# Start-up pipelining of the first weight and x loads and splits, a later bias-table matmul, and host-side repacking of x, T-set and rope arrays

A Trainium2 kernel in raw Bass, reviewed for correctness before it was run.

## The reference

~~~python
import math
import jax, jax.numpy as jnp
from jax import lax
import numpy as np
D_MODEL = 1024
BATCH = 1
SEQ = 2048
DEPTH = 2
CHUNK = 64
N_A_LAYERS = DEPTH // 2
N_B_LAYERS = DEPTH - N_A_LAYERS
RET_HEADS = D_MODEL // 256
RET_QK_DIM = D_MODEL // RET_HEADS
RET_V_DIM = 2 * D_MODEL // RET_HEADS
RET_WIDTH = RET_HEADS * RET_V_DIM
RET_IN = 2 * D_MODEL + 2 * RET_WIDTH
ROPE_BASE = 10000.0
SWA_HEADS = 16
SWA_KV_HEADS = 4
SWA_GROUP = SWA_HEADS // SWA_KV_HEADS
SWA_HEAD_DIM = D_MODEL // SWA_HEADS
SWA_WIDTH = SWA_HEADS * SWA_HEAD_DIM
SWA_IN = 2 * SWA_WIDTH
KV_WIDTH = 2 * SWA_KV_HEADS * SWA_HEAD_DIM
WINDOW = 128
WINDOW_CHUNKS = WINDOW // CHUNK
BAND = WINDOW_CHUNKS * CHUNK
REL_BUCKETS = 32
REL_MAX_DIST = 128
DN_ALPHA = (2 * DEPTH) ** 0.25
DN_BETA = (8 * DEPTH) ** -0.25
LN_EPS = 1e-5
GN_EPS = 1e-5
NEG_INF = -1e30
kernel_name = "yoco_retention_swa_sink_hybrid"
def rope(t, pos):
    half = t.shape[-1] // 2
    freqs = ROPE_BASE ** (-jnp.arange(half, dtype=jnp.float32) / half)
    ang = pos[:, None].astype(jnp.float32) * freqs[None, :]
    cos = jnp.cos(ang)[None, :, None, :]
    sin = jnp.sin(ang)[None, :, None, :]
    t1, t2 = t[..., :half], t[..., half:]
    return jnp.concatenate([t1 * cos - t2 * sin, t1 * sin + t2 * cos], axis=-1)
def t5_bucket(rp):
    nb = REL_BUCKETS // 2
    max_exact = nb // 2
    n = jnp.abs(rp)
    large = max_exact + (jnp.log(jnp.maximum(n, 1).astype(jnp.float32) / max_exact)
                         / math.log(REL_MAX_DIST / max_exact) * (nb - max_exact)).astype(jnp.int32)
    large = jnp.minimum(large, nb - 1)
    return jnp.where(rp > 0, nb, 0) + jnp.where(n < max_exact, n, large)
def post_norm(res, out, g, b):
    z = DN_ALPHA * res.astype(jnp.float32) + out.astype(jnp.float32)
    mu = z.mean(-1, keepdims=True)
    var = jnp.square(z - mu).mean(-1, keepdims=True)
    z = (z - mu) * lax.rsqrt(var + LN_EPS) * g.astype(jnp.float32) + b.astype(jnp.float32)
    return z.astype(res.dtype)
def retention_layer(x, w_in, w_out, pos):
    bsz, s, _ = x.shape
    nc = s // CHUNK
    h = x @ w_in
    q, k, v, g = jnp.split(h, [D_MODEL, 2 * D_MODEL, 2 * D_MODEL + RET_WIDTH], axis=-1)
    q = rope(q.reshape(bsz, s, RET_HEADS, RET_QK_DIM).astype(jnp.float32), pos)
    k = rope(k.reshape(bsz, s, RET_HEADS, RET_QK_DIM).astype(jnp.float32), pos) * RET_QK_DIM ** -0.5
    v = v.reshape(bsz, s, RET_HEADS, RET_V_DIM).astype(jnp.float32)
    def chunks(t):
        return t.reshape(bsz, nc, CHUNK, RET_HEADS, -1).transpose(0, 3, 1, 2, 4)
    qc, kc, vc = chunks(q), chunks(k), chunks(v)
    log_g = jnp.log(1.0 - jnp.exp2(-5.0 - jnp.arange(RET_HEADS, dtype=jnp.float32)))
    idx = jnp.arange(CHUNK)
    diff = idx[:, None] - idx[None, :]
    dec = jnp.where(diff >= 0, jnp.exp(log_g[:, None, None] * jnp.maximum(diff, 0).astype(jnp.float32)), 0.0)
    att = jnp.einsum('bhncd,bhnmd->bhncm', qc, kc) * dec[None, :, None]
    inner = jnp.einsum('bhncm,bhnme->bhnce', att, vc)
    xi = jnp.exp(log_g[:, None] * (idx + 1).astype(jnp.float32))[None, :, :, None]
    zeta = jnp.exp(log_g[:, None] * (CHUNK - 1 - idx).astype(jnp.float32))[None, :, :, None]
    g_chunk = jnp.exp(log_g * CHUNK)[None, :, None, None]
    def step(state, inp):
        qn, kn, vn = inp
        cross = jnp.einsum('bhcd,bhde->bhce', qn, state) * xi
        state = state * g_chunk + jnp.einsum('bhcd,bhce->bhde', kn * zeta, vn)
        return state, cross
    init = jnp.zeros((bsz, RET_HEADS, RET_QK_DIM, RET_V_DIM), jnp.float32)
    _, cross = lax.scan(step, init, (qc.transpose(2, 0, 1, 3, 4), kc.transpose(2, 0, 1, 3, 4), vc.transpose(2, 0, 1, 3, 4)))
    r = inner + cross.transpose(1, 2, 0, 3, 4)
    mu = r.mean(-1, keepdims=True)
    var = jnp.square(r - mu).mean(-1, keepdims=True)
    r = (r - mu) * lax.rsqrt(var + GN_EPS)
    r = r.transpose(0, 2, 3, 1, 4).reshape(bsz, s, RET_WIDTH).astype(x.dtype)
    return (jax.nn.silu(g) * r) @ w_out
def band_chunks(t, nc):
    bsz = t.shape[0]
    tc = t.reshape(bsz, nc, CHUNK, SWA_KV_HEADS, SWA_HEAD_DIM)
    tp = jnp.pad(tc, ((0, 0), (WINDOW_CHUNKS - 1, 0), (0, 0), (0, 0), (0, 0)))
    return jnp.concatenate([tp[:, w:w + nc] for w in range(WINDOW_CHUNKS)], axis=2)
def swa_layer(x, w_in, w_out, sinks, k_band, v_band, bias, key_valid):
    bsz, s, _ = x.shape
    nc = s // CHUNK
    h = x @ w_in
    q, gate = jnp.split(h, 2, axis=-1)
    q = q.reshape(bsz, nc, CHUNK, SWA_KV_HEADS, SWA_GROUP, SWA_HEAD_DIM) * SWA_HEAD_DIM ** -0.5
    sc = jnp.einsum('bncvgd,bnkvd->bvgnck', q, k_band, preferred_element_type=jnp.float32)
    sc = sc + bias[None, :, :, None]
    sc = jnp.where(key_valid[:, None, :], sc, NEG_INF)
    sink = sinks.astype(jnp.float32).reshape(1, SWA_KV_HEADS, SWA_GROUP, 1, 1, 1)
    m = jnp.maximum(sc.max(-1, keepdims=True), sink)
    p = jnp.exp(sc - m)
    p = p / (p.sum(-1, keepdims=True) + jnp.exp(sink - m))
    o = jnp.einsum('bvgnck,bnkvd->bncvgd', p.astype(v_band.dtype), v_band)
    o = o.reshape(bsz, s, SWA_WIDTH)
    return (o * jax.nn.silu(gate)) @ w_out
def setup_inputs(seed: int = 0) -> dict:
    key = jax.random.key(seed)
    ks = jax.random.split(key, 10)
    x = jax.random.normal(ks[0], (BATCH, SEQ, D_MODEL), jnp.float32)
    ret_w_in = jax.random.normal(ks[1], (N_A_LAYERS, D_MODEL, RET_IN), jnp.float32) * D_MODEL ** -0.5
    ret_w_out = jax.random.normal(ks[2], (N_A_LAYERS, RET_WIDTH, D_MODEL), jnp.float32) * (RET_WIDTH ** -0.5 * DN_BETA)
    swa_w_in = jax.random.normal(ks[3], (N_B_LAYERS, D_MODEL, SWA_IN), jnp.float32) * D_MODEL ** -0.5
    swa_w_out = jax.random.normal(ks[4], (N_B_LAYERS, SWA_WIDTH, D_MODEL), jnp.float32) * (SWA_WIDTH ** -0.5 * DN_BETA)
    swa_w_kv = jax.random.normal(ks[5], (D_MODEL, KV_WIDTH), jnp.float32) * D_MODEL ** -0.5
    swa_sinks = jax.random.normal(ks[6], (N_B_LAYERS, SWA_HEADS), jnp.float32) * 0.5
    rel_bias_table = jax.random.normal(ks[7], (REL_BUCKETS, SWA_HEADS), jnp.float32) * 0.5
    ln_gain = 1.0 + 0.02 * jax.random.normal(ks[8], (DEPTH, D_MODEL), jnp.float32)
    ln_bias = 0.02 * jax.random.normal(ks[9], (DEPTH, D_MODEL), jnp.float32)
    return {"x": x, "ret_w_in": ret_w_in, "ret_w_out": ret_w_out, "swa_w_in": swa_w_in,
            "swa_w_out": swa_w_out, "swa_w_kv": swa_w_kv, "swa_sinks": swa_sinks,
            "rel_bias_table": rel_bias_table, "ln_gain": ln_gain, "ln_bias": ln_bias}
def reference(x, ret_w_in, ret_w_out, swa_w_in, swa_w_out, swa_w_kv, swa_sinks, rel_bias_table, ln_gain, ln_bias):
    bsz, s, _ = x.shape
    nc = s // CHUNK
    pos = jnp.arange(s)
    qi = jnp.arange(CHUNK)[:, None]
    kk = jnp.arange(BAND)[None, :]
    rel = kk - (WINDOW_CHUNKS - 1) * CHUNK - qi
    bias = rel_bias_table[t5_bucket(rel)].astype(jnp.float32)
    bias = bias.transpose(2, 0, 1).reshape(SWA_KV_HEADS, SWA_GROUP, CHUNK, BAND)
    key_chunk = jnp.arange(nc)[:, None] + jnp.arange(BAND)[None, :] // CHUNK - (WINDOW_CHUNKS - 1)
    key_valid = key_chunk >= 0
    k_band = v_band = None
    for i in range(DEPTH):
        if i < N_A_LAYERS:
            out = retention_layer(x, ret_w_in[i], ret_w_out[i], pos)
        else:
            if i == N_A_LAYERS:
                kv = x @ swa_w_kv
                k_sh, v_sh = jnp.split(kv, 2, axis=-1)
                k_band = band_chunks(k_sh.reshape(bsz, s, SWA_KV_HEADS, SWA_HEAD_DIM), nc)
                v_band = band_chunks(v_sh.reshape(bsz, s, SWA_KV_HEADS, SWA_HEAD_DIM), nc)
            j = i - N_A_LAYERS
            out = swa_layer(x, swa_w_in[j], swa_w_out[j], swa_sinks[j], k_band, v_band, bias, key_valid)
        x = post_norm(x, out, ln_gain[i], ln_bias[i])
    return x
_drawn_inputs = setup_inputs
def setup_inputs(seed=0):
    import zlib
    import numpy as np
    out = dict(_drawn_inputs(seed))
    spreads = {}
    factors = {'swa_sinks': 35.358, 'rel_bias_table': 4.176}
    for name, (base, spread) in spreads.items():
        noise = np.random.default_rng([zlib.crc32(name.encode()), seed]).standard_normal(out[name].shape)
        drawn = base * np.exp(spread * noise) if base else spread * noise
        out[name] = __import__('jax').numpy.asarray(drawn.astype(out[name].dtype))
    for name, factor in factors.items():
        out[name] = (out[name] * factor).astype(out[name].dtype)
    return out
~~~

## The kernel before

This version passed the check below.

Parts that the change does not touch are left out, as marked.

~~~python
from contextlib import ExitStack
import numpy as np
import concourse.bass as bass
from concourse import mybir
ALU = mybir.AluOpType
ACT = mybir.ActivationFunctionType
AX = mybir.AxisListType
F32 = mybir.dt.float32
F32R = mybir.dt.float32r
P = 128
D = 1024
SEQ = 2048
SB = 512
HT = SB // 2
NS = SEQ // SB
NT = SB // P
KD = D // P
RH, RQ, RV = 4, 256, 512
RW = RH * RV
CHUNK = 64
NCH = SB // CHUNK
HEADS, KVH, HD = 16, 4, 64
KVC = KVH * HD
BAND = 128
NREL = 192
BUCKETS, MAX_DIST = 32, 128
ALPHA = 4.0 ** 0.25
EPS = 1e-5
NEG_INF = -1e30
DECAY = [1.0 - 2.0 ** (-5 - h) for h in range(RH)]
STATE_DECAY = [float(d ** P) for d in DECAY]
VG_ORDER = ("P1", "P2", "P6", "P5", "P7", "P4", "P3")
OUT_ORDER = ("P1", "P2", "P6", "P5", "P7", "P3", "P4")
ORDER = {"vg": VG_ORDER, "ro": OUT_ORDER, "so": OUT_ORDER}
IN_X = ("P1", "P6", "P7", "P4")
OPENS = ("P1", "P2", "P5")
RAW_B = {"P1": (0, 0), "P2": (1, 0), "P3": (1, 1)}
T_INDEX = {"P6": 0, "P5": 1, "P4": 2, "P7": 3}
VG_SLOT = {"P1": 0, "P2": 2, "P6": 3, "P5": 4, "P7": 5, "P4": 6, "P3": 7}
RO_SLOT = {"P1": 0, "P2": 1, "P6": 2, "P5": 3, "P7": 0, "P3": 1, "P4": 2}
SO_SLOT = {"P1": 2, "P2": 1, "P6": 6, "P5": 4, "P7": 3, "P3": 7, "P4": 5}
PAIRS = []
# ... lines 43 to 51 left out
NP = len(PAIRS)
HEAD = 18
VG = 4
RO, KV = 72, 100
Q0, Q1, G0, G1, SO = 104, 108, 112, 116, 120
assert NP == 134
INC = [{"vg": 2, "ro": 2, "so": 2, "kv": (2, 1, 1, 2)[i]}.get(kind, 4) for kind, _, _, i in PAIRS]
CUM = [sum(INC[:p]) for p in range(NP + 1)]
# ... lines 60 to 69 left out
X_BANKS, Y_BANKS = 0, 1
FILLS = [[p for p, (_, _, q, i) in enumerate(PAIRS) if i == 0 and (q is None or (q in IN_X) == (c == X_BANKS))]
# ... lines 72 to 82 left out
HS, LS = 4, 5
AHEAD, LOAD_AHEAD = 3, 4
PLAIN = range(VG, VG + 8)
VACANT = range(VG + 8, HEAD)
PLAIN_BLOCKS = 2
def vacant(g):
    return g // NP < PLAIN_BLOCKS and g % NP in VACANT
REAL = [g for g in range(NS * NP) if not vacant(g)]
RING = {g: n for n, g in enumerate(REAL)}
# ... lines 92 to 101 left out
LOADED, SPLITS = [], []
# ... lines 103 to 107 left out
T_SETS = 28
RO_SET, SO_SET = 16, 24
T_PLAN = [(4, 4, 0, -1, 4, 4), (5, 0, 0, -1, 5, 5), (6, 1, 0, -1, 6, 6), (7, 2, 0, 1, 8, 8), (8, 3, 0, 2, 10, 10),
# ... lines 111 to 116 left out
T_BUF = {n: b for n, b, _, _, _, _ in T_PLAN}
T_RANK = {n: i + 1 for i, (n, _, _, _, _, _) in enumerate(T_PLAN)}
T_NTH = {n: [x[1] for x in T_PLAN[:T_RANK[n]]].count(b) for n, b, _, _, _, _ in T_PLAN}
T_LAST_EARLY = [n for n, buf, _, load, _, _ in T_PLAN if buf == 4 and load < RO][-1]
# ... lines 121 to 128 left out
UNITS = [(0, c) for c in range(NCH)] + [(1, c) for c in range(NCH)]
NU = len(UNITS)
NPR = NU // 2
VISITS = NPR + 3
def visit(p):
    return p - Q1 if 0 <= p - Q1 < VISITS else None
RO_PARTS = [("P1", 0), ("P1", 1), ("P2", 0), ("P2", 1), ("P6", 0), ("P6", 1), ("P5", 0), ("P5", 1),
            ("P7", 0), ("P7", 1), ("P3", 0), ("P3", 1), ("P4", 0), ("P4", 1)]
RO_SPLITS = {61: 0, 65: 1, 67: 2, 76: 3, 78: 4, 80: 5, 81: 6, 82: 7, 85: 8, 86: 9, 87: 10, 89: 11, 90: 12, 92: 13}
RO_SUMS = {67: "S3A", 70: "S3B", 71: "S2A", 73: "S4A", 74: "S1A", 79: "S2B", 81: "S1B", 83: "S4B"}
S3A, S3B, S2A, S4A, S1A, S2B, S1B, S4B = range(1, 9)
SO_SPLITS = {SO - 2: (0,), SO - 1: (1, 2), SO + 1: (3,), SO + 3: (4,), SO + 4: (5,), SO + 6: (6,), SO + 7: (7,)}
TURN_BANK = (4, 6, 7, 4)
X_LOADS = (SO + 3, SO + 6, SO + 9, SO + 11)
NEXT_SUMS = (Q0, Q0 + 1, Q0 + 2, Q0 + 3)
SUM_LOADS = {SO + 10: 1, SO + 12: 0, 1: 2, 3: 3}
# ... lines 145 to 147 left out
def build(nc, a):
    with ExitStack() as ctx:
# ... lines 150 to 159 left out
        KB = 1024
        X = reserve(64 * KB)
# ... lines 162 to 170 left out
        R = reserve(32 * KB)
# ... lines 172 to 175 left out
        QR = reserve(8 * KB)
# ... lines 177 to 180 left out
        ST = reserve(8 * KB)
# ... lines 182 to 190 left out
        W = reserve(LS * 4 * KB)
        stage = at("stage", [P, LS, 2, 512], W)
        w_lo = at("w_lo", [P, LS, 2, 512], W, F32R)
        Z = reserve(16 * KB)
# ... lines 195 to 200 left out
        G = reserve(8 * KB)
# ... lines 202 to 209 left out
        QT, KT = reserve(4 * KB), reserve(4 * KB)
# ... lines 211 to 214 left out
        KK = reserve(4 * KB)
# ... lines 216 to 242 left out
        accs = ctx.enter_context(nc.psum_tensor("accs", [P, 4, 512], F32))
        acc = [accs[:, m, :] for m in range(4)]
        bank = [None] * 4 + [ctx.enter_context(nc.psum_tensor(f"bank{i}", [P, 512], F32)) for i in range(4, 8)]
        def signal(name):
            return ctx.enter_context(nc.semaphore(name))
        w_loaded = [signal(f"w_loaded{i}") for i in range(LS)]
        w_hi_made, w_split, products = signal("w_hi_made"), signal("w_split"), signal("products")
        x_free, y_free = signal("x_free"), signal("y_free")
        acc_free = [x_free, x_free, y_free, y_free]
        rope_loaded = signal("rope_loaded")
        x_loaded = [signal(f"x_loaded{w}") for w in range(4)]
        res_loaded = [signal(f"res_loaded{t}") for t in range(NT)]
        gb_loaded, kv_moved = signal("gb_loaded"), signal("kv_moved")
        stored = [signal(f"stored{i}") for i in range(2)]
        bias_loaded = signal("bias_loaded")
        state_stored = [signal(f"state_stored{i}") for i in range(2)]
        state_loaded = [signal(f"state_loaded{i}") for i in range(2)]
        t_loaded = [signal(f"t_loaded{i}") for i in range(5)]
        t_stored = [signal(f"t_stored{i}") for i in range(5)]
        sums_loaded = [signal(f"sums_loaded{i}") for i in range(4)]
# ... lines 263 to 287 left out
        o_full, o_copied = signal("o_full"), signal("o_copied")
        gT_made = signal("gT_made")
        g0_gated = signal("g0_gated")
        og_pool, og_dve = signal("og_pool"), signal("og_dve")
        dve_chain, pool_chain = signal("dve_chain"), signal("pool_chain")
        const_loaded, ident_loaded, table_loaded = signal("const_loaded"), signal("ident_loaded"), signal("table_loaded")
        bias_made, bias_copied, bias_spread = signal("bias_made"), signal("bias_copied"), signal("bias_spread")
        init_done = signal("init_done")
        w_qk, w_vg, w_ro, w_so, w_kv, w_swa = (a[n] for n in ("w_qk", "w_vg", "w_ro", "w_so", "w_kv", "w_swa"))
        x_turned = a["x_turned"].rearrange("(k p) n -> p k n", p=P)
        x_rows, out, t_prep, state_dram = a["x_rows"], a["out"], a["t_prep"], a["state_dram"]
        x_sums_dram = a["x_sums"]
        bias_rep = a["bias_rep"]
        REP = CHUNK * NREL
        def raw_set(i):
            if i < RO_SET:
                k, w = i % 4, w_vg[i // 4]
            elif i < SO_SET:
                k, w = i - RO_SET, w_ro
            else:
                k, w = i - SO_SET, w_so
            return w[:, :, k // 2, :, k % 2, :].rearrange("u j p n -> p u j n")
        def wait_stored(eng, n):
            eng.wait_ge(t_stored[T_BUF[n]], 16 * T_NTH[n])
        def last_set(b):
            return [n for n, buf, _, load, _, _ in T_PLAN if buf == b and load < RO][-1]
        def set_of(kind, h):
            return {"vg": 4 * h, "ro": RO_SET, "so": SO_SET}[kind]
        def weight_pair(s, p):
            if plain(s, p):
                j, i = divmod(p - VG, 4)
# ... lines 319 to 330 left out
        def bias_band(j, kvh):
            off = (4 * kvh + 2 * j) * REP + CHUNK - 1
            return bass.AP(bias_rep.tensor, off, [[NREL - 1, CHUNK], [REP, 2], [1, BAND]])
        def xbuf(s):
            return xbuf_first if s == 0 else xbuf_next
        def x_part(s, u, i):
# ... lines 337 to 354 left out
        SO_PARTS = [("P1", 2, lambda: o_part(0, 0, 4), 0, 4), ("P2", 1, lambda: o_part(0, 4, 6), 0, 2),
# ... lines 356 to 358 left out
        X_SUM_SLOT = (3, 4, 5, 7)
        SUM_PART = (3, 0, 1, 2)
# ... lines 361 to 365 left out
        def so_view(n):
# ... lines 367 to 369 left out
            return og_slot(phys, 0, j0, j1), og_slot(phys, 1, j0, j1), src()
        def x_pair(w, hl):
            first = 0 if w < 2 else 2
            last = 2 if w < 2 else 7
            k = 2 * (w % 2)
            return xs[:, first:last:1 if w < 2 else 4, hl, k:k + 2, :]
        def x_rows_of(s, w):
            return xbuf(s)[:, 2 * w:2 * w + 2, :].rearrange("p k (a n) -> p a k n", a=2)
        block = ctx.enter_context(nc.Block())
        @block.sync
        def _(sp):
            def load_pair(g):
# ... lines 382 to 386 left out
                first_use = s == (PLAIN_BLOCKS if (kind, c) == ("vg", 0) else 0)
                if first_use and q in T_INDEX:
                    for n in range(set_of(kind, c) + 2 * i, set_of(kind, c) + 2 * i + 2):
                        wait_stored(sp, n)
                sp.dma_start(stage[:, RING[g] % LS], weight_pair(s, p)).then_inc(w_loaded[RING[g] % LS], 16)
            def load_rope(H):
                need(sp, q_roped, H)
                need(sp, k_roped, H)
                s, h = divmod(H, RH)
                sp.dma_start(cs[:], a["rope_t"][h, :, :, s * SB:(s + 1) * SB]).then_inc(rope_loaded, 16)
            def load_x(s, w):
                ws = slice(2 * w, 2 * w + 2)
                sp.dma_start(xbuf(s)[:, ws, :], x_turned[:, ws, s * SB:(s + 1) * SB]).then_inc(x_loaded[w], 16)
            def store(s, t):
                sp.wait_ge(ln_dve, 8 * s + NT + t + 1)
                if s == NS - 1 and t < NT - 1:
                    sp.wait_ge(ln_pool, t + 1)
                sp.dma_start(out[s * SB + t * P:s * SB + (t + 1) * P, :], z[:, t, :]).then_inc(stored[t // 2], 16)
            def store_state(H):
                s, h = divmod(H, RH)
                if s == NS - 1:
                    return
# ... lines 409 to 411 left out
                s, h = divmod(H, RH)
                if s == 0 or s == NS:
                    return
                if (H - 2) // RH == NS - 1:
                    sp.wait_ge(state_ready, 8 * (H - 1))
                    sp.wait_ge(state_stored[h % 2], 16 * 2 * (NS - 1))
                else:
                    sp.wait_ge(state_stored[h % 2], 16 * (2 * ((H - 2) // RH) + (H - 2) % RH // 2 + 1))
                sp.dma_start(state[:, h % 2], state_dram[h]).then_inc(state_loaded[h % 2], 16)
            for w in range(4):
                load_x(0, w)
                load_pair(w)
                if w == 0:
                    sp.dma_start(ident[:], a["ident"]).then_inc(ident_loaded, 16)
            load_rope(0)
            sp.dma_start(mask[:], a["mask"]).then_inc(const_loaded, 16)
            for j in range(2):
                sp.dma_start(sink[j * CHUNK:(j + 1) * CHUNK, :].rearrange("p (v e) -> p v e", e=2),
                             bass.AP(a["swa_sinks"].tensor, 2 * j, [[0, CHUNK], [4, KVH], [1, 2]]))\
                    .then_inc(const_loaded, 16)
            for s in range(NS):
                for p in range(NP):
                    load_pair(ahead(s * NP + p, LOAD_AHEAD))
# ... lines 435 to 453 left out
                    H = RH * s + h
# ... lines 455 to 466 left out
                    if p in (RO + 10, RO + 12):
                        t = 2 + (p - RO - 10) // 2
                        sp.wait_ge(turned, 16 * (s + 1))
                        sp.dma_start(z[:, t, :], x_rows[s * SB + t * P:s * SB + (t + 1) * P, :])\
                            .then_inc(res_loaded[t], 16)
# ... lines 472 to 490 left out
                    if p == KV + 6:
# ... lines 492 to 498 left out
                        sp.dma_start(vs[lo, 1:NT, :], vt[hi, 0:NT - 1, :]).then_inc(kv_moved, 16)
                        sp.dma_start(vs[lo, 0, :], vcar[hi, :]).then_inc(kv_moved, 16)
                    if p in X_LOADS and s + 1 < NS:
                        sp.wait_ge(og_pool, 2 * (s + 1))
# ... lines 503 to 509 left out
        def _(pe):
# ... lines 511 to 515 left out
            def weights(g, u, cols=slice(0, 512)):
                return w_hi[:, RING[g] % HS, u, cols], w_lo[:, RING[g] % LS, u, cols]
            def wait_weights(g):
                pe.wait_ge(w_split, SPLITS[g])
            def x1_tile(k, cols):
                return x1_hi[:, k, cols], x1_lo[:, k, cols]
            def plain_pair(s, p, u):
                kind, c, _, i = PAIRS[p]
                g, k = s * NP + p, 2 * i + u
                if u == 0:
                    wait_weights(g)
                    if kind == "qk" and c == 0:
                        pe.wait_ge(x_split, 4 * s + i + 1)
                if kind == "qk":
                    slots = slice(0, 2) if k < 4 else slice(2, 7, 4)
                    rhs = [xs[:, slots, hl, k % 4, :] for hl in range(2)]
                else:
                    rhs = x1_tile(k, slice(0, SB))
                w = weights(g, u)
# ... lines 535 to 701 left out
            def retain(H, t):
# ... lines 703 to 712 left out
                if t == 2:
# ... lines 714 to 716 left out
                    else:
                        pe.wait_ge(x_free, emptied(s, first_pair("vg", h, "P4"), 1))
                pe.wait_ge(ret_ready, n + 1)
                need(pe, r_normed, n)
# ... lines 721 to 731 left out
                for d in range(2):
                    ds = slice(d * P, (d + 1) * P)
                    mm3(bank[6 + d][:], (kk_hi[:, t % 2, ds], kk_lo[:, t % 2, ds]), values,
                        True, True).then_inc(dstate_full, 1)
            def turn_probabilities(s, u):
                pe.wait_ge(p_normed, NU * s + u + 1)
# ... lines 738 to 772 left out
                mm.then_inc(o_full, 1)
            def attend(s, j, second):
                u = 2 * (j - 2) + second
                if 0 <= u < NU:
                    turn_probabilities(s, u)
                if not second and j < NPR:
                    score_pair(s, j)
                if not second and j >= 3:
                    weigh_pair(s, j - 3)
            pe.wait_ge(table_loaded, 32)
            nc.tensor.matmul(bank[7][0:HEADS, 0:NREL], table[:], onehot[:], start=True, stop=True)\
                .then_inc(bias_made, 1)
            for s in range(NS):
                for p in range(NP):
                    kind = PAIRS[p][0]
                    h, j = divmod(p, HEAD)
                    H = RH * s + h
                    if kind == "kv":
                        if PAIRS[p][3] == 0:
                            kv_block(s)
                        continue
                    if plain(s, p):
                        plain_vg_pair(s, p)
                    elif vacant(s * NP + p):
                        continue
                    elif kind in ("vg", "ro", "so"):
                        strassen_pair(s, p)
                    else:
                        for u in range(2):
                            plain_pair(s, p, u)
                            if 1 <= h < RH and (j, u) == (1, 1):
                                retain(H - 1, 3)
                            if 1 <= h < RH and (j, u) == (3, 0):
                                turn_r(H - 1, 2)
                            if visit(p) is not None:
                                attend(s, visit(p), u)
                    if h < RH and j == score_slot(H):
                        score(H, 0)
                    if h < RH and j in retain_slots(H):
                        t = retain_slots(H).index(j)
# ... lines 813 to 830 left out
        def _(act):
            copy = nc.scalar.activation
            def make_hi(g):
                if g >= NS * NP or vacant(g):
                    return
                act.wait_ge(w_loaded[RING[g] % LS], LOADED[g])
                need(act, products, used(before(g, HS)))
                copy(w_hi[:, RING[g] % HS], stage[:, RING[g] % LS], ACT.Copy).then_inc(w_hi_made, 1)
            def empty(s, p, m, dst, func=ACT.Copy, scale=1.0, last=None):
                act.wait_ge(products, full(s, p if last is None else last, m))
                src = acc[m].rearrange("p (c q) -> p c q", q=CHUNK) if len(dst.shape) == 3 else acc[m]
                return copy(dst, src, func, scale=scale)
            def split_x(s, w):
                act.wait_ge(x_loaded[w], 16 * (s + 1))
                if s > 0:
                    act.wait_ge(products, used((s - 1) * NP + SO + (3 if w < 2 else 5)))
                copy(x_pair(w, 0), x_rows_of(s, w), ACT.Copy).then_inc(x_hi, 1)
            def split_x_sum(n):
                act.wait_ge(x_summed, (2, 3, 1, 4)[n])
                copy(xs[:, X_SUM_SLOT[n], 0], first_x_sum(n), ACT.Copy).then_inc(xs_hi, 1)
            def next_sum_hi(s, n):
                act.wait_ge(parts_summed, s + 1)
                if n == 0:
                    act.wait_ge(scored, 16 * (s + 1))
                if n > 1:
                    act.wait_ge(sums_stored[n % 2], 64 * s + 32)
                copy(sum_hi[n % 2][:], parts[SUM_PART[n]][:], ACT.Copy).then_inc(sums_hi, 1)
            def split_ro(s, n):
                q, b = RO_PARTS[n]
# ... lines 860 to 877 left out
                else:
                    act.wait_ge(r_copied, 16 * (s + 1))
                    act.wait_ge(products, used(s * NP + RO + 11))
                copy(ro_dest(n, 0), ro_source(n), ACT.Copy).then_inc(ro_hi, 1)
            def split_so(s, n):
                q = SO_PARTS[n][0]
# ... lines 884 to 894 left out
                else:
                    act.wait_ge(og_dve, 3 * (s + 1))
                    act.wait_ge(o_full, NPR * (s + 1))
                copy(hi, src, ACT.Copy).then_inc(so_hi, 1)
            def state_to_hi(H, t):
                s, h = divmod(H, RH)
# ... lines 901 to 908 left out
                need(act, r_full, n)
                copy(st_hi[:], state[:, h % 2], ACT.Copy).then_inc(state_hi_made, 1)
            def norm_r(H, t):
                act.wait_ge(nmr_ready, 4 * H + t + 1)
                copy(r_out[:, t, :], bank[5][:], ACT.Identity, bias=nmr[:, t:t + 1],
                     scale=rstd[:, t:t + 1]).then_inc(r_normed, 1)
            def copy_r(H, t):
                s, h = divmod(H, RH)
                if t == 0:
# ... lines 918 to 921 left out
                    else:
                        act.wait_ge(x_split, 4 * (s + 1))
                act.wait_ge(turned, 4 * H + t + 1)
                copy(rT[:, 4 * h:4 * h + 4, t * P:(t + 1) * P],
                     bank[TURN_BANK[t]][:].rearrange("p (e n) -> p e n", e=4), ACT.Copy).then_inc(r_copied, 1)
            def square_z(s, t):
                act.wait_ge(z_shifted, NT * s + t + 1)
# ... lines 929 to 935 left out
            def turn_x1_hi(s, t):
                for g in range(2):
# ... lines 938 to 941 left out
                    copy(x1_hi[:, 4 * g:4 * g + 4, t * P:(t + 1) * P],
                         bank[4 + u % 4][:].rearrange("p (e n) -> p e n", e=4), ACT.Copy).then_inc(x1_hi_made, 1)
            def copy_turned(s, u):
                act.wait_ge(pT_full, NU * s + u + 1)
                if u == 0 and s + 1 < NS:
                    wait_sums_stored(act, s + 1)
                need(act, o_full, NPR * s + u // 2 - 1)
                copy(prT[:, u % 4, :], bank[5][:], ACT.Copy).then_inc(pT_copied, 1)
            def copy_weighed(s, j):
                g, c = UNITS[2 * j]
                act.wait_ge(o_full, NPR * s + j + 1)
                copy(qT[:, c:c + 2, 4 * g:4 * g + 4, :],
                     bank[6][:].rearrange("p (c a q) -> p c a q", c=2, a=4), ACT.Copy).then_inc(o_copied, 1)
            def exponentials(s, j, b):
                if b == 0:
                    act.wait_ge(lowest_ready, NPR * s + j + 1)
                    need(act, p_inv, NPR * s + j)
                for i in range(4):
                    scores, n = pr[:, j % 3, b, i, 0:BAND + 1], 4 * b + i
                    exped = copy(scores, scores, ACT.Exp, bias=lowest[:, n:n + 1], scale=-1.0,
                                 accum_out=rsum[:, n:n + 1])
                if b == 1:
                    exped.then_inc(p_exped, 1)
            for w in range(4):
                split_x(0, w)
                if w < AHEAD:
                    make_hi(w)
            for s in range(NS):
                for p in range(NP):
                    g = s * NP + p
                    h, j = divmod(p, HEAD)
                    H = RH * s + h
                    hi_behind = h < RH and (j == VG + 3 or h < RH - 1 and j == VG + 9) or p in (SO + 10, SO + 12, VG + 4 if plain(s, p) else VG + 5, RO + 8, KV - 1, KV + 2, KV + 3, Q0 + 3)
# ... lines 975 to 984 left out
                    if h < RH and j < VG:
# ... lines 986 to 996 left out
                        if j == 3:
# ... lines 998 to 1000 left out
                            act.wait_ge(products, full(s, p, 1))
                            copy(qrT[:], accs[:, 0:2, :], ACT.Copy).then_inc(x_free, 2)
                    if h < RH and j >= VG:
                        v = j - VG
# ... lines 1005 to 1007 left out
                        if v == 1 and not plain_head(H):
# ... lines 1009 to 1011 left out
                            act.wait_ge(products, full(s, p, 1))
                            copy(v_raw[:, 0:2, :], accs[:, 0:2, :], ACT.Copy).then_inc(x_free, 2)
                        if v == 3:
                            act.wait_ge(q_roped, H + 1)
                            copy(qr_hi[:], qrT[:], ACT.Copy).then_inc(q_hi_made, 1)
                            make_hi(ahead(g))
                        if v == 2 and plain_head(H):
                            state_to_hi(H, 0)
                        if v == 4 and plain_head(H):
# ... lines 1021 to 1028 left out
                            act.wait_ge(products, used(s * NP + VG + 2) + 1)
                            copy(v_hi[:, 0:2, :], accs[:, 0:2, :], ACT.Copy).then_inc(v_hi_made, 1)
                            act.wait_ge(products, used(s * NP + VG + 3))
                            copy(v_hi[:, 2:4, :], accs[:, 2:4, :], ACT.Copy).then_inc(v_hi_made, 1)
                            make_hi(ahead(g))
                        elif v == 4:
                            act.wait_ge(y_free, emptied(s, first_pair("vg", h, "P2"), 3))
                            need(act, turned, 4 * H)
                            if h == 0:
                                need(act, stored[1], 32 * s)
                            copy(v_hi[:, 0:2, :], v_raw[:, 0:2, :], ACT.Copy).then_inc(v_hi_made, 1)
                        if plain_head(H):
                            if j - 1 in retain_slots(H)[:2]:
# ... lines 1042 to 1151 left out
        def _(dve):
# ... lines 1153 to 1416 left out
            def ln_scale(t):
                nc.vector.scalar_tensor_tensor(out=z[:, t, 0:512], in0=z[:, t, 0:512], scalar=rstd[:, t:t + 1],
                                               in1=gb[:, 1, 0:512], op0=ALU.mult, op1=add).then_inc(ln_dve, 1)
            def ln_gain(t):
                mark(nc.vector.scalar_tensor_tensor(out=z[:, t, :], in0=z[:, t, :], scalar=mv[:, t, 0:1],
                                                    in1=gb[:, 0, :], op0=sub, op1=ALU.mult))
            def ln_bias(s, w, t):
                dve.wait_ge(dve_chain, chain[0])
                dve.wait_ge(rstd_ready, 24 * s + 16 + NT * w + t + 1)
# ... lines 1426 to 1501 left out
                    dve.wait_ge(p_normed, NU * s + 2 * j - 2)
                nc.vector.reciprocal(rinv[:, j % 2, :], rsum[:]).then_inc(p_inv, 1)
            def query_out(s, p, c, m):
                dve.wait_ge(products, full(s, p, m))
                nc.vector.tensor_scalar(qT[:, :, 4 * c + m, :], acc[m].rearrange("p (c q) -> p c q", q=CHUNK),
                                        -HD ** -0.5, None, ALU.mult).then_inc(acc_free[m], 1)
            def split_query(H):
                dve.wait_ge(q_hi_made, H + 1)
                nc.vector.tensor_tensor(qr_lo[:], qrT[:], qr_hi[:].bitcast(F32), sub).then_inc(q_split, 1)
            for w in range(4):
                split_x(0, w)
                if w < AHEAD:
                    make_lo(w)
            for t in (kcar, vcar):
                nc.vector.memset(t[:], 0.0).then_inc(init_done, 1)
            dve.wait_ge(bias_made, 1)
            nc.vector.tensor_scalar(brow[:], bank[7][0:HEADS, 0:NREL], -1.0, None, ALU.mult).then_inc(bias_copied, 1)
            first_x_sums()
            dve.wait_ge(init_done, 3)
            dve.wait_ge(const_loaded, 48)
            link(nc.vector.tensor_scalar(sink[:], sink[:], -1.0, None, ALU.mult))
            for s in range(NS):
                for p in range(NP):
                    g = s * NP + p
                    h, j = divmod(p, HEAD)
                    H = RH * s + h
# ... lines 1528 to 1550 left out
                    if h < RH and j >= VG:
# ... lines 1552 to 1560 left out
                        if not plain_head(H) and v == 3:
                            dve.wait_ge(products, full(s, p, 1))
                            dve.wait_ge(x_free, emptied(s, first_pair("vg", h, "P1"), 1))
                            nc.vector.tensor_tensor(v_raw[:, 0:2, :], v_raw[:, 0:2, :], accs[:, 2:4, :], add)\
                                .then_inc(y_free, 2)
# ... lines 1566 to 1589 left out
                        if not plain_head(H) and v == 10:
                            dve.wait_ge(x_free, emptied(s, first_pair("vg", h, "P7"), 1))
                            nc.vector.tensor_tensor(sg[:, 2:4, :], sg[:, 2:4, :], accs[:, 2:4, :], add)\
                                .then_inc(y_free, 2)
# ... lines 1594 to 1599 left out
                        if not plain_head(H) and v == 13:
                            dve.wait_ge(products, full(s, p, 1))
                            dve.wait_ge(x_free, emptied(s, first_pair("vg", h, "P6"), 1))
                            nc.vector.tensor_tensor(sg[:, 0:2, :], sg[:, 0:2, :], accs[:, 2:4, :], add)\
                                .then_inc(y_free, 2)
# ... lines 1605 to 1653 left out
                    if p == Q1 + 3:
                        dve.wait_ge(kv_moved, 80 * (s + 1))
                        nc.vector.tensor_copy(kcar[:], kT[:, :, SB:SB + CHUNK])
                        nc.vector.tensor_copy(vcar[CHUNK:P, :], vt[CHUNK:P, NT - 1, :]).then_inc(carry_saved, 1)
                    if visit(p) is not None and visit(p) <= NPR:
                        if visit(p) > 0:
# ... lines 1660 to 1718 left out
        def _(pool):
# ... lines 1720 to 1726 left out
            def load_t(n, in_block, at_slot):
# ... lines 1728 to 1731 left out
                    pool.wait_ge(t_stored[b], 16 * (T_NTH[n] - 1))
                if b == 4 and at_slot < 0:
                    pool.wait_ge(bias_copied, 1)
                if b == 4 and at_slot > RO:
                    pool.wait_ge(ln_dve, 8 * in_block + NT)
                elif at_slot > RO:
                    pool.wait_ge(r_summed, 8 * (in_block + 1))
                    pool.wait_ge(ro_split, 14 * in_block + (10 if b < 2 else 14))
                for u in range(2):
                    pool.dma_start(t_buf[b][:, u], raw_set(n)[:, u]).then_inc(t_loaded[b], 16)
            def store_t(n):
                pool.wait_ge(t_made, T_RANK[n])
                pool.dma_start(t_prep[n // 2, :, :, n % 2, :].rearrange("t p n -> p t n"),
                               t_buf[T_BUF[n]][:].rearrange("p u j n -> p (u j) n")).then_inc(t_stored[T_BUF[n]], 16)
            def load_part(s, n):
                pool.wait_ge(r_full, 16 * s)
                pool.wait_ge(dstate_full, 32 * s)
                pool.wait_ge(ro_split, 14 * (s - 1) + 6)
                pool.wait_ge(r_summed, 8 * s)
                wait_sums_stored(pool, s - 1)
                pool.wait_ge(products, used((s - 1) * NP + RO + 14 + 3 * n))
                u, i = divmod(n, 2)
                pool.dma_start(parts[n][:], x_turned[:, 4 * u:4 * u + 4, s * SB + i * HT:s * SB + (i + 1) * HT])\
                    .then_inc(parts_loaded, 16)
            def inverse_root(n, i):
                s, k = divmod(n, 24)
                pool.wait_ge(var_ready, n + 1)
                if k < 4:
                    need(pool, ln_dve, 8 * s)
                elif k < 20:
                    pool.wait_ge(r_normed, 16 * s + k - 3)
                else:
                    pool.wait_ge(ln_dve, 8 * s + i + 1)
                tt(rstd[:, i:i + 1], ve[:, i:i + 1], half[:], ALU.pow).then_inc(rstd_ready, 1)
            def gate(H, t):
                if plain_head(H):
                    pool.wait_ge(x_free, emptied(H // RH, first_pair("vg", 0, "P4"), 1))
                    pool.wait_ge(y_free, emptied(H // RH, first_pair("vg", 0, "P3"), 3))
                else:
                    pool.wait_ge(gate_made, 2 * in_seven(H))
                pool.wait_ge(r_normed, 4 * H + t + 1)
                tt(r_out[:, t, :], r_out[:, t, :], sg[:, t, :], ALU.mult).then_inc(gated, 1)
            def last_norm():
# ... lines 1775 to 1786 left out
                for t in range(3):
                    gain(t)
                    inverse_root(first + t + 1, t + 1)
                    bias_of(t)
            pool.dma_start(table[:], a["rel_bias_table"]).then_inc(table_loaded, 16)
            pool.dma_start(onehot[:], a["onehot"]).then_inc(table_loaded, 16)
            nc.gpsimd.memset(half[:], -0.5).then_inc(init_done, 1)
            for w in range(4):
                pool.wait_ge(x_loaded[w], 16)
            for n, _, in_block, at_slot, _, _ in T_PLAN:
                if at_slot < 0:
                    load_t(n, in_block, at_slot)
            pool.wait_ge(init_done, 3)
            for s in range(NS):
                for p in range(NP):
                    h, j = divmod(p, HEAD)
                    H = RH * s + h
                    if p < NT and s > 0:
                        inverse_root(24 * s - NT + p, p)
                    if p == 30 and s == 0:
                        pool.wait_ge(bias_copied, 1)
                        pool.dma_start(bias_rep.rearrange("(h q n) -> h q n", q=CHUNK, n=NREL),
                                       brow[:].unsqueeze(1).to_broadcast([HEADS, CHUNK, NREL])).then_inc(bias_spread, 16)
                    if 1 <= h <= RH and j == 0:
                        gate(H - 1, 0)
# ... lines 1812 to 1851 left out
def rope_tables():
    half = RQ // 2
    freqs = np.float32(10000.0) ** (-np.arange(half, dtype=np.float32) / np.float32(half))
    ang = (np.arange(SEQ, dtype=np.float32)[None, :] * freqs[:, None]).astype(np.float32).astype(np.float64)
    cos, sin = np.cos(ang).astype(np.float32).astype(np.float64), np.sin(ang).astype(np.float32).astype(np.float64)
    i = np.arange(SEQ, dtype=np.float64) % P
    tables = np.zeros((RH, P, 4, SEQ), np.float32)
    for h, d in enumerate(DECAY):
        q, k = d ** (i + 1 - P), d ** (P - 1 - i) * RQ ** -0.5
        tables[h] = np.stack([cos * q, sin * q, cos * k, sin * k], 1).astype(np.float32)
    return tables
def bucket_onehot():
    rel = np.arange(NREL) - 127
    nb = BUCKETS // 2
    exact = nb // 2
    n = np.abs(rel)
    big = np.log(np.maximum(n, 1).astype(np.float32) / np.float32(exact)) / np.float32(np.log(MAX_DIST / exact))
    big = np.minimum(exact + (big * np.float32(nb - exact)).astype(np.int32), nb - 1)
    bucket = np.where(rel > 0, nb, 0) + np.where(n < exact, n, big)
    return (np.arange(BUCKETS)[:, None] == bucket[None, :]).astype(np.float32)
def constants():
    i = np.arange(P, dtype=np.float64)
    mask = (i[:, None] <= i[None, :]).astype(np.float32)
    return {"rope_t": rope_tables(), "mask": mask, "ident": np.eye(P, dtype=np.float32), "onehot": bucket_onehot()}
def weight_slots(w_in, w_out, w_swa, w_sout, w_kv):
    def halves(w):
        return w.reshape(2, -1, 2, P, 2, 512).transpose(0, 4, 1, 3, 2, 5)
    qk = w_in[:, :2 * D].reshape(4, 2, P, 2, RH, RQ).transpose(4, 0, 2, 1, 3, 5).reshape(RH, 4, P, 2, 512)
    vg = w_in[:, 2 * D:].reshape(2, 2, 2, P, 2, RH, RV).transpose(5, 0, 4, 1, 3, 2, 6)
    swa = w_swa.reshape(4, 2, P, 2, 2, 512).transpose(3, 4, 0, 2, 1, 5)
    kv = w_kv.reshape(4, 2, P, 512).transpose(0, 2, 1, 3)
    return {"w_qk": qk, "w_vg": vg, "w_ro": halves(w_out), "w_so": halves(w_sout), "w_kv": kv, "w_swa": swa}
def kernel(x, ret_w_in, ret_w_out, swa_w_in, swa_w_out, swa_w_kv, swa_sinks, rel_bias_table, ln_gain, ln_bias):
    import concourse.bacc as bacc
    from concourse.bass_utils import run_bass_kernel_spmd
    x = np.asarray(x)
    arrays = {"x_rows": x[0], "x_turned": x[0].T, "swa_sinks": swa_sinks, "rel_bias_table": rel_bias_table, "ln_gain": ln_gain, "ln_bias": ln_bias}
    arrays.update(weight_slots(*(np.asarray(w) for w in (ret_w_in[0], ret_w_out[0], swa_w_in[0], swa_w_out[0], swa_w_kv))))
    arrays.update(constants())
    arrays = {n: np.ascontiguousarray(v) for n, v in arrays.items()}
    nc = bacc.Bacc("TRN2", target_bir_lowering=False, num_devices=1)
    aps = {n: nc.dram_tensor(n, v.shape, mybir.dt.from_np(v.dtype), kind="ExternalInput").ap()
           for n, v in arrays.items()}
    aps["bias_rep"] = nc.dram_tensor("bias_rep", (HEADS * CHUNK * NREL,), F32, kind="Internal").ap()
    aps["t_prep"] = nc.dram_tensor("t_prep", (T_SETS // 2, 4, P, 2, 512), F32, kind="Internal").ap()
    aps["x_sums"] = nc.dram_tensor("x_sums", (4, 2, P, 4, HT), F32, kind="Internal").ap()
    aps["state_dram"] = nc.dram_tensor("state_dram", (RH, P, 2, RV), F32, kind="Internal").ap()
    aps["out"] = nc.dram_tensor("out", (SEQ, D), F32, kind="ExternalOutput").ap()
# ... lines 1900 to 1903 left out
~~~

## The change

The change shortens the kernel's start by halving the first x and weight transfers. TensorE can then begin the first product once half of pair 0 has been loaded and split into its hi and lo parts. The relative-bias matmul moves off the head of the TensorE stream to a point after pair 1, and the carry memsets and the identity load are reordered to keep the critical path clear. The host now lays out x, the Strassen weight sets and the rope tables so that each on-chip load reads one contiguous run per partition.

~~~diff
--- before.py
+++ after.py
@@ -249,8 +249,10 @@
         w_hi_made, w_split, products = signal("w_hi_made"), signal("w_split"), signal("products")
         x_free, y_free = signal("x_free"), signal("y_free")
         acc_free = [x_free, x_free, y_free, y_free]
         rope_loaded = signal("rope_loaded")
+        first_x_loaded, first_w_loaded = signal("first_x_loaded"), signal("first_w_loaded")
+        first_hi, first_split = signal("first_hi"), signal("first_split")
         x_loaded = [signal(f"x_loaded{w}") for w in range(4)]
         res_loaded = [signal(f"res_loaded{t}") for t in range(NT)]
         gb_loaded, kv_moved = signal("gb_loaded"), signal("kv_moved")
         stored = [signal(f"stored{i}") for i in range(2)]
@@ -293,21 +295,13 @@
         const_loaded, ident_loaded, table_loaded = signal("const_loaded"), signal("ident_loaded"), signal("table_loaded")
         bias_made, bias_copied, bias_spread = signal("bias_made"), signal("bias_copied"), signal("bias_spread")
         init_done = signal("init_done")
         w_qk, w_vg, w_ro, w_so, w_kv, w_swa = (a[n] for n in ("w_qk", "w_vg", "w_ro", "w_so", "w_kv", "w_swa"))
-        x_turned = a["x_turned"].rearrange("(k p) n -> p k n", p=P)
+        x_slots, x_parts, w_sets = a["x_slots"], a["x_parts"], a["w_sets"]
         x_rows, out, t_prep, state_dram = a["x_rows"], a["out"], a["t_prep"], a["state_dram"]
         x_sums_dram = a["x_sums"]
         bias_rep = a["bias_rep"]
         REP = CHUNK * NREL
-        def raw_set(i):
-            if i < RO_SET:
-                k, w = i % 4, w_vg[i // 4]
-            elif i < SO_SET:
-                k, w = i - RO_SET, w_ro
-            else:
-                k, w = i - SO_SET, w_so
-            return w[:, :, k // 2, :, k % 2, :].rearrange("u j p n -> p u j n")
         def wait_stored(eng, n):
             eng.wait_ge(t_stored[T_BUF[n]], 16 * T_NTH[n])
         def last_set(b):
             return [n for n, buf, _, load, _, _ in T_PLAN if buf == b and load < RO][-1]
@@ -392,12 +386,12 @@
             def load_rope(H):
                 need(sp, q_roped, H)
                 need(sp, k_roped, H)
                 s, h = divmod(H, RH)
-                sp.dma_start(cs[:], a["rope_t"][h, :, :, s * SB:(s + 1) * SB]).then_inc(rope_loaded, 16)
+                sp.dma_start(cs[:], a["rope_t"][h, s]).then_inc(rope_loaded, 16)
             def load_x(s, w):
                 ws = slice(2 * w, 2 * w + 2)
-                sp.dma_start(xbuf(s)[:, ws, :], x_turned[:, ws, s * SB:(s + 1) * SB]).then_inc(x_loaded[w], 16)
+                sp.dma_start(xbuf(s)[:, ws, :], x_slots[s, w]).then_inc(x_loaded[w], 16)
             def store(s, t):
                 sp.wait_ge(ln_dve, 8 * s + NT + t + 1)
                 if s == NS - 1 and t < NT - 1:
                     sp.wait_ge(ln_pool, t + 1)
@@ -417,13 +411,15 @@
                     sp.wait_ge(state_stored[h % 2], 16 * 2 * (NS - 1))
                 else:
                     sp.wait_ge(state_stored[h % 2], 16 * (2 * ((H - 2) // RH) + (H - 2) % RH // 2 + 1))
                 sp.dma_start(state[:, h % 2], state_dram[h]).then_inc(state_loaded[h % 2], 16)
-            for w in range(4):
+            for u, x_sem, w_sem in ((0, first_x_loaded, first_w_loaded), (1, x_loaded[0], w_loaded[0])):
+                sp.dma_start(xbuf(0)[:, u, :], x_slots[0, 0, :, u]).then_inc(x_sem, 16)
+                sp.dma_start(stage[:, 0, u, :], weight_pair(0, 0)[:, u, :]).then_inc(w_sem, 16)
+            for w in range(1, 4):
                 load_x(0, w)
                 load_pair(w)
-                if w == 0:
-                    sp.dma_start(ident[:], a["ident"]).then_inc(ident_loaded, 16)
+            sp.dma_start(ident[:], a["ident"]).then_inc(ident_loaded, 16)
             load_rope(0)
             sp.dma_start(mask[:], a["mask"]).then_inc(const_loaded, 16)
             for j in range(2):
                 sp.dma_start(sink[j * CHUNK:(j + 1) * CHUNK, :].rearrange("p (v e) -> p v e", e=2),
@@ -521,9 +517,11 @@
                 return x1_hi[:, k, cols], x1_lo[:, k, cols]
             def plain_pair(s, p, u):
                 kind, c, _, i = PAIRS[p]
                 g, k = s * NP + p, 2 * i + u
-                if u == 0:
+                if g == 0 and u == 0:
+                    pe.wait_ge(first_split, 2)
+                elif u == 0 or g == 0:
                     wait_weights(g)
                     if kind == "qk" and c == 0:
                         pe.wait_ge(x_split, 4 * s + i + 1)
                 if kind == "qk":
@@ -778,11 +776,8 @@
                 if not second and j < NPR:
                     score_pair(s, j)
                 if not second and j >= 3:
                     weigh_pair(s, j - 3)
-            pe.wait_ge(table_loaded, 32)
-            nc.tensor.matmul(bank[7][0:HEADS, 0:NREL], table[:], onehot[:], start=True, stop=True)\
-                .then_inc(bias_made, 1)
             for s in range(NS):
                 for p in range(NP):
                     kind = PAIRS[p][0]
                     h, j = divmod(p, HEAD)
@@ -799,8 +794,12 @@
                         strassen_pair(s, p)
                     else:
                         for u in range(2):
                             plain_pair(s, p, u)
+                            if (s, p, u) == (0, 1, 1):
+                                pe.wait_ge(table_loaded, 32)
+                                nc.tensor.matmul(bank[7][0:HEADS, 0:NREL], table[:], onehot[:], start=True, stop=True)\
+                                    .then_inc(bias_made, 1)
                             if 1 <= h < RH and (j, u) == (1, 1):
                                 retain(H - 1, 3)
                             if 1 <= h < RH and (j, u) == (3, 0):
                                 turn_r(H - 1, 2)
@@ -961,9 +960,17 @@
                     exped = copy(scores, scores, ACT.Exp, bias=lowest[:, n:n + 1], scale=-1.0,
                                  accum_out=rsum[:, n:n + 1])
                 if b == 1:
                     exped.then_inc(p_exped, 1)
-            for w in range(4):
+            act.wait_ge(first_x_loaded, 16)
+            copy(x_pair(0, 0)[:, :, 0, :], x_rows_of(0, 0)[:, :, 0, :], ACT.Copy).then_inc(first_hi, 1)
+            act.wait_ge(first_w_loaded, 16)
+            copy(w_hi[:, 0, 0, :], stage[:, 0, 0, :], ACT.Copy).then_inc(first_hi, 1)
+            act.wait_ge(x_loaded[0], 16)
+            copy(x_pair(0, 0)[:, :, 1, :], x_rows_of(0, 0)[:, :, 1, :], ACT.Copy).then_inc(x_hi, 1)
+            act.wait_ge(w_loaded[0], LOADED[0])
+            copy(w_hi[:, 0, 1, :], stage[:, 0, 1, :], ACT.Copy).then_inc(w_hi_made, 1)
+            for w in range(1, 4):
                 split_x(0, w)
                 if w < AHEAD:
                     make_hi(w)
             for s in range(NS):
@@ -1507,14 +1514,28 @@
                                         -HD ** -0.5, None, ALU.mult).then_inc(acc_free[m], 1)
             def split_query(H):
                 dve.wait_ge(q_hi_made, H + 1)
                 nc.vector.tensor_tensor(qr_lo[:], qrT[:], qr_hi[:].bitcast(F32), sub).then_inc(q_split, 1)
-            for w in range(4):
+            for t in (kcar, vcar):
+                nc.vector.memset(t[:], 0.0).then_inc(init_done, 1)
+            for u in range(2):
+                if u == 0:
+                    dve.wait_ge(first_hi, 1)
+                else:
+                    dve.wait_ge(x_hi, 1)
+                nc.vector.tensor_tensor(x_pair(0, 1)[:, :, u, :], x_rows_of(0, 0)[:, :, u, :],
+                                        x_pair(0, 0)[:, :, u, :].bitcast(F32), sub)\
+                    .then_inc(first_split if u == 0 else x_split, 1)
+                if u == 0:
+                    dve.wait_ge(first_hi, 2)
+                else:
+                    dve.wait_ge(w_hi_made, 1)
+                nc.vector.tensor_tensor(w_lo[:, 0, u, :], stage[:, 0, u, :], w_hi[:, 0, u, :].bitcast(F32), sub)\
+                    .then_inc(first_split if u == 0 else w_split, 1)
+            for w in range(1, 4):
                 split_x(0, w)
                 if w < AHEAD:
                     make_lo(w)
-            for t in (kcar, vcar):
-                nc.vector.memset(t[:], 0.0).then_inc(init_done, 1)
             dve.wait_ge(bias_made, 1)
             nc.vector.tensor_scalar(brow[:], bank[7][0:HEADS, 0:NREL], -1.0, None, ALU.mult).then_inc(bias_copied, 1)
             first_x_sums()
             dve.wait_ge(init_done, 3)
@@ -1737,9 +1758,9 @@
                 elif at_slot > RO:
                     pool.wait_ge(r_summed, 8 * (in_block + 1))
                     pool.wait_ge(ro_split, 14 * in_block + (10 if b < 2 else 14))
                 for u in range(2):
-                    pool.dma_start(t_buf[b][:, u], raw_set(n)[:, u]).then_inc(t_loaded[b], 16)
+                    pool.dma_start(t_buf[b][:, u], w_sets[n, :, u]).then_inc(t_loaded[b], 16)
             def store_t(n):
                 pool.wait_ge(t_made, T_RANK[n])
                 pool.dma_start(t_prep[n // 2, :, :, n % 2, :].rearrange("t p n -> p t n"),
                                t_buf[T_BUF[n]][:].rearrange("p u j n -> p (u j) n")).then_inc(t_stored[T_BUF[n]], 16)
@@ -1749,11 +1770,9 @@
                 pool.wait_ge(ro_split, 14 * (s - 1) + 6)
                 pool.wait_ge(r_summed, 8 * s)
                 wait_sums_stored(pool, s - 1)
                 pool.wait_ge(products, used((s - 1) * NP + RO + 14 + 3 * n))
-                u, i = divmod(n, 2)
-                pool.dma_start(parts[n][:], x_turned[:, 4 * u:4 * u + 4, s * SB + i * HT:s * SB + (i + 1) * HT])\
-                    .then_inc(parts_loaded, 16)
+                pool.dma_start(parts[n][:], x_parts[s, n]).then_inc(parts_loaded, 16)
             def inverse_root(n, i):
                 s, k = divmod(n, 24)
                 pool.wait_ge(var_ready, n + 1)
                 if k < 4:
@@ -1858,9 +1877,9 @@
     tables = np.zeros((RH, P, 4, SEQ), np.float32)
     for h, d in enumerate(DECAY):
         q, k = d ** (i + 1 - P), d ** (P - 1 - i) * RQ ** -0.5
         tables[h] = np.stack([cos * q, sin * q, cos * k, sin * k], 1).astype(np.float32)
-    return tables
+    return np.ascontiguousarray(tables.reshape(RH, P, 4, NS, SB).transpose(0, 3, 1, 2, 4))
 def bucket_onehot():
     rel = np.arange(NREL) - 127
     nb = BUCKETS // 2
     exact = nb // 2
@@ -1879,14 +1898,24 @@
     qk = w_in[:, :2 * D].reshape(4, 2, P, 2, RH, RQ).transpose(4, 0, 2, 1, 3, 5).reshape(RH, 4, P, 2, 512)
     vg = w_in[:, 2 * D:].reshape(2, 2, 2, P, 2, RH, RV).transpose(5, 0, 4, 1, 3, 2, 6)
     swa = w_swa.reshape(4, 2, P, 2, 2, 512).transpose(3, 4, 0, 2, 1, 5)
     kv = w_kv.reshape(4, 2, P, 512).transpose(0, 2, 1, 3)
-    return {"w_qk": qk, "w_vg": vg, "w_ro": halves(w_out), "w_so": halves(w_sout), "w_kv": kv, "w_swa": swa}
+    def sets(w):
+        return w.reshape(2, -1, P, 2, 512).transpose(1, 2, 0, 3, 4)
+    heads = w_in[:, 2 * D:].reshape(D, 2, RH, RV)
+    w_sets = np.concatenate([sets(heads[:, :, h].reshape(D, 2 * RV)) for h in range(RH)] + [sets(w_out), sets(w_sout)])
+    return {"w_sets": w_sets, "w_qk": qk, "w_vg": vg, "w_ro": halves(w_out), "w_so": halves(w_sout), "w_kv": kv, "w_swa": swa}
+def x_layouts(x):
+    turned = x.T.reshape(KD, P, SEQ)
+    slots = turned.reshape(4, 2, P, NS, SB).transpose(3, 0, 2, 1, 4)
+    parts = turned.reshape(2, 4, P, NS, 2, HT).transpose(3, 0, 4, 2, 1, 5).reshape(NS, 4, P, 4, HT)
+    return {"x_rows": x, "x_slots": slots, "x_parts": parts}
 def kernel(x, ret_w_in, ret_w_out, swa_w_in, swa_w_out, swa_w_kv, swa_sinks, rel_bias_table, ln_gain, ln_bias):
     import concourse.bacc as bacc
     from concourse.bass_utils import run_bass_kernel_spmd
     x = np.asarray(x)
-    arrays = {"x_rows": x[0], "x_turned": x[0].T, "swa_sinks": swa_sinks, "rel_bias_table": rel_bias_table, "ln_gain": ln_gain, "ln_bias": ln_bias}
+    arrays = {"swa_sinks": swa_sinks, "rel_bias_table": rel_bias_table, "ln_gain": ln_gain, "ln_bias": ln_bias}
+    arrays.update(x_layouts(x[0]))
     arrays.update(weight_slots(*(np.asarray(w) for w in (ret_w_in[0], ret_w_out[0], swa_w_in[0], swa_w_out[0], swa_w_kv))))
     arrays.update(constants())
     arrays = {n: np.ascontiguousarray(v) for n, v in arrays.items()}
     nc = bacc.Bacc("TRN2", target_bir_lowering=False, num_devices=1)
~~~

## The check

The check is the build for the chip, then a run in the instruction-level simulator with its race detector on. The run must end, and the outputs must be finite and agree with the reference within bounds. The ways it can end:

A. it passes
B. a data race: two accesses to the same memory (SBUF, PSUM or DRAM) that nothing orders, a PSUM bank conflict among them
C. a semaphore race: a wait that different increments can meet, or an increment or clear that is not ordered with a wait and can change what the wait sees
D. deadlock or hang: instructions wait on each other for ever, whether the build finds the cycle, the simulator stops, or the run times out
E. NaN or inf turns up in an output or on the way
F. wrong values: finite, but they differ from the reference by more than the check allows
G. a read of memory that was never written or still holds another tile's data, or an access out of bounds
H. the build refuses the kernel: no space, an operand or instruction that the hardware rules do not allow, or a check of the builder such as low-precision accumulation
I. the chip stops the program with an error

## The review, before the run

**First-pair handshake (most new synchronisation).** SP sends x u=0 on `first_x_loaded`, weights u=0 on `first_w_loaded`, then the u=1 halves on `x_loaded[0]` and `w_loaded[0]`. Each old semaphore still gets one 16 for pair 0, so `LOADED[0]` and `16 * (s + 1)` keep their meaning.

- ScalarE makes four copies. Two raise `first_hi` to 2, one raises `x_hi` to 1 and one raises `w_hi_made` to 1.
- VectorE waits for `first_hi` 1, `first_hi` 2, `x_hi` 1 and `w_hi_made` 1. It raises `first_split` to 2, then `x_split` to 1 and `w_split` to 1.
- TensorE waits for `first_split` 2 before u=0. Through `elif u == 0 or g == 0` it takes the ordinary weight and x waits before u=1.
- The loops resume at `range(1, 4)`, so later totals are unchanged. Each new semaphore has one incrementing engine or one DMA, so no wait can be met by the wrong increment.

**Halves and aliasing.** `w_lo` lies over `stage`, so the VectorE subtraction is in place.
- The u=0 write covers `[:, 0, 0, :]`. ScalarE and the second DMA touch `[:, 0, 1, :]`, which is disjoint.
- In `xs`, `x_pair(0, hl)[:, :, u, :]` is exactly the k=u slice that `xs[:, slots, hl, k % 4, :]` reads. The u=1 writes interleave with u=0 reads but share no bytes. The earlier version already interleaved k=2:4 writes with k=0,1 reads.

**Reuse.** Pair 5 goes to `stage` slot 0 and pair 4 to `w_hi` slot 0. `make_hi` shows its `products` wait. The ring guard of `load_pair` is left out but unchanged. TensorE's pair 0 products follow `first_split`, `x_split` and `w_split`, and these follow both ScalarE reads and all four DMAs. The half-load of x is therefore also ordered before `first_x_sums` on VectorE. For pair 0, Pool's `x_loaded` wait now counts only the u=1 load, but the visible Pool code directly after these waits only starts T loads.

**Bias matmul.** It now follows `(s, p, u) == (0, 1, 1)`, and p=1 is a qk pair, so it runs exactly once.
- Deadlock: VectorE finishes all four splits before it waits for `bias_made`. Pairs 0 and 1 need only splits 0 and 1. `table_loaded` comes from Pool's first two DMAs. Pool's wait for `bias_copied` before the first T load holds back nothing that pairs 0 and 1 need. No cycle is found.
- Memory: `table` and `onehot` are read later than before. The first `T_PLAN` entry is buffer 4 at slot -1, so Pool waits for `bias_copied` ahead of every T load. `first_x_sums` is after `bias_made` in VectorE order. Start-up writes by SP, ScalarE and VectorE were unordered with this read before too, so no overlap can be hidden there.
- PSUM: the output is bank 7 and the open group is in `accs`, so its start flag clears no other group's bits. VectorE still reads bank 7 at the same point of its own stream.

**Memsets.** `kcar` and `vcar` are cleared earlier on the same engine, and `init_done` still totals 3.

**Layouts.**
- `x_slots` has axes (s, w, p, u, n), and row 128(2w+u)+p matches the old view.
- `x_parts` index 2u+i matches `divmod(n, 2)`.
- `w_sets` has 4·4+8+4 = 28 sets. Row 512u+128k+p (1024u for `w_out`) and column half j agree with the removed `raw_set`.
- `rope_t[h, s]` is [P, 4, SB], the shape of `cs`.
- No visible use of `x_turned` or `raw_set` remains.

**Numerics and operands.** The same hi/lo subtraction runs on the same values. All operands start at partition 0. The sliced access patterns have at most three dimensions.

**Least trusted place.** It is the later read of `table` and `onehot`, because their addresses are in lines not shown. A writer released only by pair 0 or pair 1 products could overlap it. The visible releases of that kind refill only `stage` and `w_hi`.

Chances: A 90%, B 4%, C 1%, D 1.5%, E 0.5%, F 1%, G 0.5%, H 1.3%, I 0.2%.

Forecast: A.

## The result

The version passed the check. It also gave the right result on a Trainium2 chip.

## Which parts matter

Each of these was run through the same check:

- the change without its part at lines 965 to 1511 (from `for w in range(4):`) of the kernel before: deadlocked ("DeadlockException: Deadlock detected! / simulate(): machine quiescent with 37 timeline(s) still parked — deadlock: /   core 0 I-14624: parked on SemWait { wait: SyncWait { sync_type: semaphore, id: 107, ant_name: Some("products"), wait_mode: sem_ge_imm, wait_value: Some(4), wait_reg: None }, receive_overhead_ns: 8 }")

## Why

**First-pair handshake.** This is the one place where a run with a part left out decides.

TensorE's first product now waits on `pe.wait_ge(first_split, 2)`. The only two increments of that semaphore are in the new VectorE start-up code, `.then_inc(first_split if u == 0 else x_split, 1)` and `.then_inc(first_split if u == 0 else w_split, 1)`, each taken once for u=0. These in turn wait on `first_hi` 1 and 2, which the new ScalarE code raises.

Without the part at lines 965 to 1511, the run deadlocked with an instruction parked on `products` at 4. A qk pair contributes `INC` of 4, so 4 is what pair 0 would leave. In code order the holder comes first: TensorE sits in `plain_pair(0, 0, 0)` at `first_split`, which nothing raises. The reported waiter needs pair 0 finished and waits for TensorE. The message shows neither the engine of I-14624 nor TensorE's own wait; both steps are read from the code. By its line range the omitted part holds the new memsets but not the deletion of the old ones at lines 1515 and 1516, so that run may also have lacked two increments of `init_done`; in code order VectorE would still park earlier, at `bias_made`, and Pool at `bias_copied`. The small slip is to leave the new wait without its matching increments.

**Separate semaphores for the halves.** x u=0 has `first_x_loaded` and weight u=0 has `first_w_loaded`. The u=1 halves keep `x_loaded[0]` and `w_loaded[0]`. Every wait for 16 is therefore met by one transfer alone, and later counts such as `16 * (s + 1)` stay valid. With both halves on one semaphore, a wait for 16 could be met by a mix of the two: the Trainium skill (DMA: Bandwidth & Descriptors) reports stale reads when two transfers in flight share one. That variant was not run.

**Memory of the halves.** `w_lo` and `stage` share `W`, so VectorE's subtraction is in place. It follows ScalarE's read of the same half through `first_hi` 2 or `w_hi_made` 1. While u=0 is rewritten, the second weight transfer and ScalarE touch, within that slot of `stage`, only `stage[:, 0, 1, :]`. Waiting on `first_hi` 1 before the weight subtraction would let VectorE overwrite bytes ScalarE may still read (not run).

**TensorE's second half.** `elif u == 0 or g == 0` takes the ordinary weight and x waits again for u=1 of pair 0. With `elif u == 0` in its place, u=1 of pair 0 would read `xs` and `w_hi` and `w_lo` with only `first_split` behind it, which says nothing about u=1 (not run).

**Bias matmul.** It runs once, after pair 1, at `(s, p, u) == (0, 1, 1)`. VectorE finishes the start-up splits before `dve.wait_ge(bias_made, 1)`, so pairs 0 and 1 have what they need and no cycle closes. Had that VectorE wait stood ahead of the splits, VectorE would wait for TensorE while TensorE waited for the splits (not run).

**Host layouts.** `x_slots[s, w]` gives row 128(2w+u)+p. `x_parts[s, n]` keeps n = 2u+i. `w_sets` has 16+8+4 = 28 sets, equal to `T_SETS`, with row 512u+128k+p (1024u for `w_out`). `rope_t[h, s]` has the shape of `cs`. A swap of axes that kept the shapes could give finite wrong values (not run).

**Not settled.** No run isolates the moved matmul, the memsets or the repacking; their safety rests on the full pass and on reading. The addresses of `table` and `onehot` and the `load_pair` guard are in lines left out. No timing is shown, so whether the start became shorter is open.

## On a chip

Here the chip question is answered by the stated result: the version also gave the right result on a Trainium2 chip. A simulator pass alone would leave open the real arrival order of the halves, because the Trainium skill (DMA: Bandwidth & Descriptors) says that two transfers are not ordered by their queue and that only the full semaphore count shows the data landed; the code waits for 16 on a separate semaphore for each half. Any gain in time on the chip is not shown.

## The review in hindsight

The forecast of A was right. The deciding step was the count across three engines: ScalarE "raise `first_hi` to 2, one raises `x_hi` to 1 and one raises `w_hi_made` to 1", then VectorE raises `first_split` to 2, and only then does TensorE start u=0. The run without the ScalarE and VectorE start-up part deadlocked, which fits this chain being load-bearing.

The check that each old semaphore "still gets one 16 for pair 0" was the other useful step, because it shows why the later totals hold. The bias matmul was cleared by placing VectorE's splits before its `bias_made` wait, which is the right order to look at.

The doubt about `table` and `onehot` pointed at lines left out and did not come true. No real flaw in the argument appears.

## What to carry to other kernels

When a first step is split so that a consumer can start on half the data, list for every new wait the increments that meet it, engine by engine: with the producing part absent, this kernel parked with a downstream wait on `products` as the visible symptom. Follow such a report back to the earliest wait that nothing raises. Give each half-transfer its own semaphore, since two transfers in flight on one semaphore can meet a wait for 16 between them, and check that the second half's consumer takes its own wait.
